# A change to a kernel

A Trainium2 kernel in Tile. Each change is traced through the code before it is run; then its result is given, and at the end why.

## The inputs

From the reference program:

~~~python
D_MODEL = 1024
BATCH = 1
SEQ = 512
DEPTH = 1
GRID_W = 64
CTX_LEN = 256
NA_HEADS = 8
NA_HEAD_DIM = 64
NA_WIN_ROWS = 8
NA_WIN_COLS = 16
GDN_HEADS = 4
GDN_HEAD_DIM = 128
GDN_CONV = 5
GDN_CHUNK = 64
D_FF = 2816
N_MOD = 9
ROPE_THETA = 10000.0
LN_EPS = 1e-6
NORM_EPS = 1e-6
DEEPNORM_ALPHA = (2 * DEPTH) ** 0.25
DEEPNORM_BETA = (8 * DEPTH) ** -0.25
NA_W = NA_HEADS * NA_HEAD_DIM
GDN_W = GDN_HEADS * GDN_HEAD_DIM
IN_SIZES = (NA_W, NA_W, NA_W, 3 * GDN_W, GDN_W, 2 * GDN_HEADS, 2 * GDN_HEADS, D_MODEL, D_MODEL)
kernel_name = 'hybrid_natten_gdn_macaron_dit_layer'
_drawn_inputs = setup_inputs
def setup_inputs(seed: int = 0) -> dict:
    key = jax.random.key(seed)
    ks = jax.random.split(key, 22)
    f32 = jnp.float32
    def nrm(k, shape, scale=1.0):
        return jax.random.normal(k, shape, f32) * scale
    n_in = sum(IN_SIZES)
    dt = jnp.exp(jax.random.uniform(ks[14], (DEPTH, 2, GDN_HEADS), f32, math.log(1e-3), math.log(1e-1)))
    return {
        'x': nrm(ks[0], (BATCH, SEQ, D_MODEL)),
        'c': nrm(ks[1], (BATCH, D_MODEL)),
        'ctx': nrm(ks[2], (BATCH, CTX_LEN, D_MODEL)),
        'c_ctx': nrm(ks[3], (D_MODEL,)),
        'w_ada': nrm(ks[4], (DEPTH, D_MODEL, N_MOD * D_MODEL), 0.5 * D_MODEL ** -0.5),
        'b_ada': nrm(ks[5], (DEPTH, N_MOD * D_MODEL), 0.02),
        'ln_g': 1.0 + nrm(ks[6], (DEPTH, 3, D_MODEL), 0.02),
        'ln_b': nrm(ks[7], (DEPTH, 3, D_MODEL), 0.02),
        'ffn1_w_in': nrm(ks[8], (DEPTH, D_MODEL, 2 * D_FF), D_MODEL ** -0.5),
        'ffn1_w_out': nrm(ks[9], (DEPTH, D_FF, D_MODEL), DEEPNORM_BETA * D_FF ** -0.5),
        'w_in': nrm(ks[10], (DEPTH, D_MODEL, n_in), D_MODEL ** -0.5),
        'na_rpb': nrm(ks[11], (DEPTH, NA_HEADS, 2 * NA_WIN_ROWS - 1, 2 * NA_WIN_COLS - 1), 0.1),
        'gdn_conv_w': nrm(ks[12], (DEPTH, GDN_CONV, 3 * GDN_W), GDN_CONV ** -0.5),
        'gdn_a_log': jnp.log(jax.random.uniform(ks[13], (DEPTH, 2, GDN_HEADS), f32, 1.0, 16.0)),
        'gdn_dt_bias': dt + jnp.log(-jnp.expm1(-dt)),
        'gdn_norm_w': 1.0 + nrm(ks[15], (DEPTH, GDN_HEAD_DIM), 0.02),
        'w_pa': nrm(ks[16], (DEPTH, NA_W, D_MODEL), NA_W ** -0.5),
        'w_pb': nrm(ks[17], (DEPTH, GDN_W, D_MODEL), GDN_W ** -0.5),
        'w_o': nrm(ks[18], (DEPTH, D_MODEL, D_MODEL), DEEPNORM_BETA * D_MODEL ** -0.5),
        'ffn2_w_in': nrm(ks[19], (DEPTH, D_MODEL, 2 * D_FF), D_MODEL ** -0.5),
        'ffn2_w_out': nrm(ks[20], (DEPTH, D_FF, D_MODEL), DEEPNORM_BETA * D_FF ** -0.5),
    }
def setup_inputs(seed=0):
    import zlib
    import numpy as np
    out = dict(_drawn_inputs(seed))
    spreads = {}
    factors = {'ctx': 5.743,
     'c_ctx': 3.452,
     'b_ada': 7.221,
     'na_rpb': 8.0,
     'gdn_a_log': 5.941,
     'gdn_dt_bias': 3.325,
     'gdn_norm_w': 8.0}
    for name, (base, spread) in spreads.items():
        noise = np.random.default_rng([zlib.crc32(name.encode()), seed]).standard_normal(out[name].shape)
        drawn = base * np.exp(spread * noise) if base else spread * noise
        out[name] = __import__('jax').numpy.asarray(drawn.astype(out[name].dtype))
    for name, factor in factors.items():
        out[name] = (out[name] * factor).astype(out[name].dtype)
    return out
~~~

## The kernel

This version passes the check below. Parts that the changes do not touch are left out, as marked.

~~~python
import math
from contextlib import ExitStack
import numpy as np
import concourse.bass as bass
import concourse.tile as tile
from concourse import mybir
F32 = mybir.dt.float32
F32R = mybir.dt.float32r
AF = mybir.ActivationFunctionType
ALU = mybir.AluOpType
AX = mybir.AxisListType.X
PSUM = bass.MemoryType.PSUM
DRAM = bass.MemoryType.DRAM
P = 128
D = 1024
KT = D // P
NX = 512
NCT = 256
NF = 22
HF = NF // 2
EPS = 1e-6
ALPHA = 2.0 ** 0.25
NEG = -1.0e30
NA_C0 = (0, 8, 24, 32)
# ... lines 25 to 27 left out
C_ID = 0
# ... lines 29 to 40 left out
    tiles, idx = [], {}
# ... lines 42 to 46 left out
WIN_COLS, WIN_IDX = _win_index()
def body(ctx, tc, I, out, dbg=None):
    nc = tc.nc
    V, S, G, T = nc.vector, nc.scalar, nc.gpsimd, nc.tensor
    dbg = dbg or {}
    def pool(name, side="left", space=None):
        kw = dict(name=name, bufs=1, reuse_waits="tile")
        if space is not None:
            kw["space"] = space
        else:
            kw["side"] = side
        g = tc.tile_pool(**kw)
        st = ExitStack()
        p = st.enter_context(g)
        return p, st.close
    uid = [0]
    def tl(p, shape, tag, bufs=1, dt=F32):
        uid[0] += 1
        return p.tile(list(shape), dt, name=f"{tag}_{uid[0]}", tag=tag, bufs=bufs)
# ... lines 66 to 70 left out
    ident = cst[:, C_ID:C_ID + P]
# ... lines 72 to 77 left out
    def rsqrt_eps(sp, src, n, scale=None):
# ... lines 79 to 93 left out
    def ln_norm(sp, dst, src, act=False, eng=V):
        mv, rs = ln_stats(sp, src)
        if act:
            nb = tl(sp, [P, 1], "nb", 4)
            V.scalar_tensor_tensor(nb[:], mv[:, 0:1], -1.0, rs[:], op0=ALU.mult, op1=ALU.mult)
            S.activation(dst, src[:], AF.Identity, bias=nb[:, 0:1], scale=rs[:, 0:1])
        else:
            eng.tensor_scalar(dst, src[:], mv[:, 0:1], rs[:, 0:1], op0=ALU.subtract, op1=ALU.mult)
    def split(src, hi, lo, eng=None):
        S.copy(hi, src)
        V.tensor_tensor(lo, src, hi.bitcast(F32), ALU.subtract)
    def to_u(tp, pp, xn, uh, ul, c0, scale, shift, bufs=1, tag="ps", pb=8):
        u32 = tl(tp, [P, KT, P], "u32", bufs)
        for hb in range(2):
            ps = tl(pp, [P, 4, P], tag, pb)
            for q in range(4):
                k = hb * 4 + q
                T.transpose(ps[:, q, :], xn[:, k * P:(k + 1) * P], ident)
            for q in range(4):
                k = hb * 4 + q
                S.activation(u32[:, k, :], ps[:, q, :], AF.Identity, bias=shift[:, k:k + 1], scale=scale[:, k:k + 1])
        split(u32[:], uh[:, :, c0:c0 + P], ul[:, :, c0:c0 + P])
    class Stream:
        def __init__(self, wp, srcs, bufs, ahead):
            self.wp, self.srcs, self.bufs, self.ahead = wp, list(srcs), bufs, ahead
            self.q, self.i, self.extra = [], 0, {}
        def fill(self, n):
            while len(self.q) < n and self.i < len(self.srcs):
                src, p, bufs = self.srcs[self.i], self.wp, self.bufs
                if isinstance(src, tuple):
                    if src[1] not in self.extra:
# ... lines 125 to 135 stand in the diff
            self.fill((self.ahead if ahead is None else ahead) + 1)
            return self.q.pop(0)
    def mm3(ps, wh, wl, uh, ul, nk=KT, kw=P):
        for k in range(nk):
            a, b = wh[:, k * kw:k * kw + P], wl[:, k * kw:k * kw + P]
# ... lines 141 to 147 stand in the diff
            hh, hl = hs[i]
            first, last = done[t] == 0, done[t] == len(hs) - 1
            done[t] += 1
            sl = slice(t * P, (t + 1) * P)
            for d in range(2):
                T.matmul(banks[t][d][:], hh[:, sl], wh[:, d * 512:(d + 1) * 512], start=first, stop=False)
            for d in range(2):
# ... lines 155 to 168 stand in the diff
            tail = [(i, ws.get(0)) for i in range(n - kl, n)]
            for t in range(ntt):
                for i, w in tail:
                    one(i, t, *w)
        return banks, tail
    def bcast_cols(pp, dst, cols, scale):
        for hb in range(2):
            ps = tl(pp, [P, 512], "ps", 8)
            for q in range(4):
                k = hb * 4 + q
                T.transpose(ps[:, q * P:(q + 1) * P], cols[:, k:k + 1].broadcast_to([P, P]), ident)
            S.activation(dst[:, hb * 512:(hb + 1) * 512], ps[:], AF.Copy, scale=scale)
    def load_ln(p, i):
        g = tl(p, [P, D], "lng")
        b = tl(p, [P, D], "lnb")
        nc.sync.dma_start(g[:], I["ln_g"][i:i + 1, :].broadcast_to([P, D]))
        nc.sync.dma_start(b[:], I["ln_b"][i:i + 1, :].broadcast_to([P, D]))
        return g, b
    def post_ln(sp, t, g, b):
        mv, rs = ln_stats(sp, t)
        V.scalar_tensor_tensor(t[:], t[:], mv[:, 0:1], g[:], op0=ALU.subtract, op1=ALU.mult)
        V.scalar_tensor_tensor(t[:], t[:], rs[:, 0:1], b[:], op0=ALU.mult, op1=ALU.add)
    def ffn_unit(tp, pp, A, B, uh, ul, n, hh, hl):
        pa = tl(pp, [P, n], "ps", 8)
        pb = tl(pp, [P, n], "ps", 8)
        mm3(pa[:], A[0], A[1], uh, ul)
        mm3(pb[:], B[0], B[1], uh, ul)
        glu(tp, pa, pb, n, hh, hl)
# ... lines 197 to 201 left out
    def dot_cols(tp, raw, crow, col, c):
        pr = tl(tp, [P, D], "adap")
# ... lines 204 to 209 left out
    def ada_gen(tp, wp, crow):
        for sec in range(2, 9):
            which = [(0, colx)] + ([(1, colc)] if sec < 5 else [])
            sl = slice(sec * 8, sec * 8 + 8)
            for k in range(KT):
                raw = tl(wp, [P, D], "wr", 3)
# ... lines 216 to 225 left out
    wp, close_wp = pool("w1")
# ... lines 227 to 229 left out
    uxh = tl(up, [P, KT, NX], "uxh", 1, F32R)
    uxl = tl(up, [P, KT, NX], "uxl", 1, F32R)
    uch = tl(up, [P, KT, NCT], "uch", 1, F32R)
    ucl = tl(up, [P, KT, NCT], "ucl", 1, F32R)
    def rows(w, ks):
        return [w[k * P:(k + 1) * P, :] for k in ks]
# ... lines 236 to 238 left out
    tp, close_tp = pool("t1")
# ... lines 240 to 245 left out
    def modulate_k(pp, kind, k):
        w, col, uh, ul, n = (0, colx, uxh, uxl, NX) if kind == "x" else (1, colc, uch, ucl, NCT)
        for sec in range(2):
            raw = tl(wp, [P, D], "wr", 3)
# ... lines 250 to 254 left out
        ps = tl(pp, [P, n], "ps", PSB[0])
# ... lines 256 to 280 left out
    w0, acc0 = [], []
    def start_f(f):
        for j in range(2):
            raw = tl(wp, [P, D], "wr", 3)
            nc.sync.dma_start(raw[:], I["up1"][2 * f + j])
            if 2 * f + j < 3:
                hi, lo = tl(wp, [P, D], "wh", 3, F32R)[:], tl(wp, [P, D], "wl", 3, F32R)[:]
            else:
                hi, lo = [tl(hxp, [P, 2, NX], "hx", HF, F32R)[:].rearrange("p a n -> p (a n)") for _ in range(2)]
# ... lines 290 to 293 left out
        (wh, wl), ps, sl = w0[i], acc0[i][:], slice(k * P, (k + 1) * P)
# ... lines 295 to 304 left out
    hx, hc = [], []
# ... lines 306 to 310 left out
    pp, close_pp = pool("pp1", space=PSUM)
    ws = Stream(wp, order1(), 3, 1)
# ... lines 313 to 323 left out
        for _ in range(n):
            next(ada, None)
    accx = [tl(ap_, [P, D], f"ax{t}") for t in range(4)]
# ... lines 327 to 331 left out
    def up_phase(hx, hc, fs):
        for f in fs:
            A, B = ws.get(), ws.get()
# ... lines 335 to 341 left out
    gp, close_gp = pool("g1")
    for kind, n, hs, acc, col in (("x", 4, hx, accx, colx), ("c", 2, hc, accc, colc)):
        g = tl(gp, [P, D], "g")
        bcast_cols(pp, g, secs(col, 2), 0.5)
        banks, tail = down(pp, ws, hs, n, 2 if kind == "x" else 0, tail if kind == "c" else ())
        for t in range(n):
            xr = tl(gp, [P, D], "xr", 1)
            nc.sync.dma_start(xr[:], tok_src(kind, t))
            for d in range(2):
                sl = slice(d * 512, (d + 1) * 512)
# ... lines 352 to 354 left out
    hx, hc = up_phase([], [], range(HF, NF))
    for _ in ada:
# ... lines 357 to 359 left out
    lp, close_lp = pool("l1")
    gx = tl(lp, [P, D], "g")
    bcast_cols(pp, gx, secs(colx, 2), 0.5)
    x1d = tl(dp, [4, P, D], "x1d")
    def evac1(p, banks, acc, out, g):
        for t in range(len(banks)):
            for d in range(2):
                sl = slice(d * 512, (d + 1) * 512)
# ... lines 368 to 370 left out
    def finish1(p, pp, kind, t, h, lng, lnb, uh, ul, tag="ps", pb=8):
        col = colx if kind == "x" else colc
        post_ln(p, h, lng, lnb)
        if kind == "x":
            nc.sync.dma_start(x1d[t], h[:])
        if f"x1{kind}" in dbg:
            nc.sync.dma_start(dbg[f"x1{kind}"][t * P:(t + 1) * P, :], h[:])
        y = tl(p, [P, D], "y1", 2)
        ln_norm(p, y[:], h, act=True)
        to_u(p, pp, y, uh, ul, t * P, secs(col, 4), secs(col, 3), 1, tag, pb)
    wp2, close_wp2 = pool("w1b")
    ws.extra["tail"] = (wp2, 4)
    bx, tail = down(pp, ws, hx, 4, KL1)
    close_hxp()
    ux, close_ux = pool("u2x", "right")
    uc, close_uc = pool("u2c", "right")
    fc, close_fc = pool("fc", "right")
    uxh = tl(ux, [P, KT, NX], "uxh", 1, F32R)
    uxl = tl(ux, [P, KT, NX], "uxl", 1, F32R)
    uch = tl(uc, [P, KT, NCT], "uch", 1, F32R)
# ... lines 391 to 399 stand in the diff
    evac1(lp, bc, accc, x1c, gc)
    close_wp2()
    close_lp()
    close_hcp()
    close_ap()
    close_wp()
    close_pp()
    pm, close_pm = pool("pm", space=PSUM)
    pg, close_pg = pool("pg", space=PSUM)
    wp, close_wp = pool("w2")
    WB = 2
    PMB = [3]
    mp, close_mp = pool("m2")
    kc = tl(mp, [P, 4, NCT], "kc")
    vc = tl(mp, [P, 2, 512], "vc")
    obd = tl(dp, [4, P, NX], "obd")
# ... lines 416 to 431 stand in the diff
        return ws.get()
    def win_x(w, halves=1):
        px = tl(pm, [P, NX], "pm", PMB[0])
        n = NX // halves
        for i in range(halves):
            mm3(px[:, i * n:(i + 1) * n], w[0], w[1], uxh[:, :, i * n:(i + 1) * n], uxl[:, :, i * n:(i + 1) * n])
        return px
    def win_c(w):
# ... lines 440 to 445 stand in the diff
    beta = tl(gd, [P, 2, 6, 4], "beta")
    gcum = tl(gd, [P, 2, 6, 4], "gcum")
    eg = tl(gd, [P, 2, 6, 4], "eg")
    neg = tl(gd, [P, 2, 6, 4], "neg")
    egt = tl(gd, [P, 2, 6, 4], "egt")
    etg = tl(gd, [P, 2, 6, 4], "etg")
    ktok = [tl(gd, [P, 6, P], "ktok", 4) for _ in range(4)]
# ... lines 453 to 458 stand in the diff
    aex = tl(ga_, [P, 8], "aex")
    nc.sync.dma_start(aex[:], I["a_log"].broadcast_to([P, 8]))
    cw = tl(ga_, [P, 12, 5], "cw")
# ... lines 462 to 468 stand in the diff
    def decay():
        wh, wl = win_w("ab", 0)
        abT = tl(ga_, [P, 772], "convc", 2)
        px = win_x((wh, wl))
        S.copy(abT[0:16, NCT:NCT + NX], px[0:16, :])
        pc = win_c((wh, wl))
        S.copy(abT[0:16, 0:NCT], pc[0:16, :])
        ps = tl(pg, [P, 2, 6, 16], "pg", 5)
        for d, ch in enumerate((FWD_CH, BWD_CH)):
            for s in range(6):
                T.transpose(ps[:, d, s, :], abT[0:16, ch[s] * P:(ch[s] + 1) * P], ident[0:16, 0:16])
        ta = tl(ga_, [P, 2, 6, 4], "ta")
        for d in range(2):
            S.activation(beta[:, d], ps[:, d, :, 8 + 4 * d:12 + 4 * d], AF.Exp, scale=-1.0)
            V.tensor_tensor(ta[:, d], ps[:, d, :, 4 * d:4 * d + 4], dtb[:, None, 4 * d:4 * d + 4].to_broadcast([P, 6, 4]), ALU.add)
# ... lines 484 to 507 left out
        ps = tl(pg, [P, 2, 24], "pg", 5)
        for d, c in enumerate((C_U, C_L)):
            T.matmul(ps[:, d, :], cst[:, c:c + P], ta[:, d].rearrange("p s h -> p (s h)"), start=True, stop=True)
        V.tensor_copy(gcum[:].rearrange(fl), ps[:])
        ps = tl(pg, [P, 2, 24], "pg", 5)
        for d, c in enumerate((C_SL, C_SF)):
            T.matmul(ps[:, d, :], cst[:, c:c + P], gcum[:, d].rearrange("p s h -> p (s h)"), start=True, stop=True)
        S.activation(egt[:].rearrange(fl), ps[:], AF.Exp)
        V.tensor_tensor(etg[:].rearrange(fl), ps[:], gcum[:].rearrange(fl), ALU.subtract)
        S.activation(etg[:], etg[:], AF.Exp)
        S.activation(eg[:], gcum[:], AF.Exp)
        V.tensor_scalar(neg[:], eg[:], -1.0, None, op0=ALU.mult)
# ... lines 520 to 526 stand in the diff
            S.copy(R[:, 2:258], pc[:])
        S.copy(R[:, 262:774], px[:])
        S.activation(C[:, lo:], R[:, lo:772], AF.Copy, scale=cw[:, j, 0:1])
        for i in range(1, 5):
            V.scalar_tensor_tensor(C[:, lo:], R[:, lo + i:772 + i], cw[:, j, i:i + 1], C[:, lo:], op0=ALU.mult, op1=ALU.add)
        S.activation(C[:, lo:], C[:, lo:], AF.Silu)
        return C
    def to_tok(C, lo, n):
        ps = tl(pg, [P, n, P], "pg", 5)
        for t in range(n):
            T.transpose(ps[:, t, :], C[:, lo + t * P:lo + (t + 1) * P], ident)
        return ps
    def l2n(ps, dst, n):
        sq = tl(ga_, [P, 4, P], "sq", 2)
        S.activation(sq[:, 0:n], ps[:], AF.Square)
        ss = tl(ga_, [P, 4], "ss", 2)
        V.tensor_reduce(ss[:, 0:n], sq[:, 0:n], AX, ALU.add)
        rs = rsqrt_eps(ga_, ss[:, 0:n], n)
        V.tensor_tensor(dst, ps[:], rs[:, :, None].to_broadcast([P, n, P]), ALU.mult)
    def rot(kn, dst):
        t1 = tl(ga_, [P, 4, P], "t1")
        t2 = tl(ga_, [P, 4, P], "t2")
        V.tensor_tensor(t1[:], kn[:], rope[:, 0], ALU.mult)
        kv = kn[:].rearrange("p t (a h f) -> p (t a) h f", a=2, h=2)
        sv = rope[:, 1].rearrange("p t (a h f) -> p (t a) h f", a=2, h=2)
        tv = t2[:].rearrange("p t (a h f) -> p (t a) h f", a=2, h=2)
# ... lines 553 to 618 stand in the diff
    pm, close_pm = pool("pmb", space=PSUM)
    pgq, close_pgq = pool("pgb", space=PSUM)
    PMB[0] = 2
    gq, close_gq = pool("gq")
    def mats_of(s):
        return [(0, FWD_CH[s], 0), (0, FWD_CH[s], 1), (1, BWD_CH[s], 0), (1, BWD_CH[s], 1)]
    def gram(p, s, bd, g):
        mats = mats_of(s)
        gr = tl(pgq, [P, 4, P], "pq", 2)
        for m, (d, c, i) in enumerate(mats):
            T.transpose(gr[:, m, :], gcum[:, d, s, 2 * p + i:2 * p + i + 1].broadcast_to([P, P]), ident)
        Dt = tl(gq, [P, 4, P], "Dt", 2)
        for m, (d, c, i) in enumerate(mats):
            msk = cst[:, (C_MF if d == 0 else C_MB):][:, 0:P]
            V.scalar_tensor_tensor(Dt[:, m], gr[:, m], gcum[:, d, s, 2 * p + i:2 * p + i + 1], msk, op0=ALU.subtract, op1=ALU.add)
# ... lines 634 to 649 left out
    def base_inverse(bd, rd):
        L = tl(gq, [P, 32, 32], "L")
# ... lines 652 to 657 left out
        for q in range(4):
            dst = tr[32 * q:32 * q + 32] if q < 2 else L[32 * q:32 * q + 32]
# ... lines 660 to 674 left out
    Tts = [tl(gq, [P, 4, P], f"Tt{i}") for i in range(4)]
    for t in T6s + Tts:
        G.memset(t[:], 0.0)
    inv_n = [0]
    def inverse(g, rd, Bt):
        T0 = tl(gq, [P, 4, 32], "T0", 2)
        T1 = tl(gq, [P, 4, 32], "T1", 2)
        for dst, m in ((T1, 0), (T0, 2)):
            nc.sync.dma_start(dst[:, m:m + 2], bass.AP(rd.tensor, rd.offset + (g + 4 * m) * 4096, [[32, P], [4 * 4096, 2], [1, 32]]))
        fl = lambda t, m: t[:, m:m + 2].rearrange("p m c -> p (m c)")
        V.transpose(fl(T0, 0), fl(T1, 0))
        V.transpose(fl(T1, 2), fl(T0, 2))
        blk = [slice(32 * b, 32 * b + 32) for b in range(4)]
        T6, Tt = T6s[inv_n[0] % 2], Tts[inv_n[0] % 4]
        inv_n[0] += 1
        sysm = lambda b: slice(0, 2) if b % 2 else slice(2, 4)
        for b, r in enumerate(blk):
            o = 32 * (b % 2)
            G.tensor_copy(T6[r, :, o:o + 32], T0[r])
            G.tensor_copy(Tt[r, :, 32 * b:32 * b + 32], T1[r])
        py = tl(pgq, [P, 2, 32], "pi", 2)
        for i in range(2):
            for b, r in enumerate(blk):
                q, m = blk[b ^ 1], i if b % 2 else 2 + i
                T.matmul(py[r, i, :], Bt[q, m, r], T0[q, m, :], start=True, stop=True, tile_position=(32 * (b ^ 1), 32 * b))
        Y = tl(gq, [P, 2, 32], "Y2", 2)
        V.tensor_copy(Y[:], py[:])
        p0 = tl(pgq, [P, 2, 32], "pi", 2)
        p1 = tl(pgq, [P, 2, 32], "pi", 2)
        for i in range(2):
            for b, r in enumerate(blk):
                m = i if b % 2 else 2 + i
                T.matmul(p0[r, i, :], T1[r, m, :], Y[r, i, :], start=True, stop=True, tile_position=(32 * b, 32 * b))
        for i in range(2):
            for b, r in enumerate(blk):
                m = i if b % 2 else 2 + i
                T.matmul(p1[blk[b ^ 1], i, :], Y[r, i, :], T1[r, m, :], start=True, stop=True, tile_position=(32 * b, 32 * (b ^ 1)))
# ... lines 712 to 716 left out
        hb = [slice(0, 64), slice(64, 128)]
        py = tl(pgq, [P, 2, 64], "pi", 2)
# ... lines 719 to 737 left out
    def scan_step(p, s, Tt, At, Sst):
# ... lines 739 to 751 left out
        pv = tl(pgq, [P, 4, P], "pc", 2)
        for m in range(4):
            T.matmul(pv[:, m, :], Tt[:, m], rs[m], start=True, stop=True)
        vn = tl(gq, [P, 4, P], "vn", 2)
# ... lines 756 to 770 left out
        if s >= 2:
# ... lines 772 to 782 left out
            else:
                V.tensor_tensor(ot[:], ot[:], o2[:], ALU.add)
                G.tensor_tensor(oacc[:, cf - 2], oacc[:, cf - 2], ot[:, 0:2], ALU.add)
                G.tensor_tensor(oacc[:, cb - 2], oacc[:, cb - 2], ot[:, 2:4], ALU.add)
        return Sn
    def gdn_out(p):
        oacc = oaccs[p]
        for t2 in range(2):
            o = oacc[:, 2 * t2:2 * t2 + 2].rearrange("p t i c -> p (t i) c")
            sq = tl(gq, [P, 4, P], "r", 2)
            S.activation(sq[:], o, AF.Square)
            ss = tl(gq, [P, 4], "ss", 2)
            V.tensor_reduce(ss[:], sq[:], AX, ALU.add)
            rs = rsqrt_eps(gq, ss[:], 4, 1.0 / 128.0)
            V.tensor_tensor(o, o, rs[:, :, None].to_broadcast([P, 4, P]), ALU.mult)
        for i in range(2):
            ps = tl(pgq, [P, 4, P], "pc", 2)
            for t in range(4):
                T.transpose(ps[:, t, :], oacc[:, t, i, :], ident)
            o = tl(gq, [P, NX], "otmp")
            S.activation(o[:], ps[:].rearrange("p t c -> p (t c)"), AF.Copy, scale=nw[:, 0:1])
            nc.sync.dma_start(obd[2 * p + i], o[:])
    Sst = [None, None]
    res, rds, inv = {}, {}, {}
    def grams(bi):
        bd = tl(dp, [16 * MSTR], f"bd{bi}")[:]
        rds[bi] = tl(dp, [64, 1024], f"rd{bi}")[:]
        for j in range(4):
            res[(bi, j)] = gram(j % 2, 2 * bi + j // 2, bd, j)
        return base_inverse(bd, rds[bi])
    def step(gen, n=8):
        for _ in range(n):
            next(gen, None)
# ... lines 816 to 843 left out
    scan_of(1, 2)
    scan_of(1, 3)
    inv_of(2, 2)
    inv_of(2, 3)
    for j in range(4):
# ... lines 849 to 866 stand in the diff
    close_gd()
    close_pgq()
# ... lines 869 to 962 stand in the diff
    close_pg()
    close_pm()
    pp, close_pp = pool("pp3", space=PSUM)
    wp, close_wp = pool("w3")
    x2p, close_x2p = pool("x2")
    x2 = [tl(x2p, [P, D], f"x2{t}") for t in range(4)]
    up, close_up = pool("u3")
    uxh = tl(up, [P, KT, NX], "uxh", 1, F32R)
    uxl = tl(up, [P, KT, NX], "uxl", 1, F32R)
    lp, close_lp = pool("l3")
    gx = tl(lp, [P, D], "gx")
    bcast_cols(pp, gx, secs(colx, 5), 0.5)
    lng, lnb = load_ln(lp, 1)
    ws = Stream(wp, rows(I["w_o"], range(KT)), 5, 2)
    banks, _ = down(pp, ws, [(yh[:, k], yl[:, k]) for k in range(KT)], 4, 4)
    for t in range(4):
        xr = tl(lp, [P, D], "xr", 2)
        nc.sync.dma_start(xr[:], x1d[t])
        h = x2[t]
        for d in range(2):
            sl = slice(d * 512, (d + 1) * 512)
            V.tensor_tensor(h[:, sl], banks[t][d][:], gx[:, sl], ALU.mult)
        V.scalar_tensor_tensor(h[:], xr[:], ALPHA, h[:], op0=ALU.mult, op1=ALU.add)
        post_ln(lp, h, lng, lnb)
        if "x2" in dbg:
            nc.sync.dma_start(dbg["x2"][t * P:(t + 1) * P, :], h[:])
        y = tl(lp, [P, D], "y1", 2)
        ln_norm(lp, y[:], h)
        to_u(lp, pp, y, uxh, uxl, t * P, secs(colx, 7), secs(colx, 6), 1)
    close_lp()
    close_yp()
    hp2, close_hp2 = pool("h2", "right")
    tp, close_tp = pool("t2")
    hs = []
    ws = Stream(wp, [I["up2"][i] for i in range(2 * NF)] + rows(I["dn2"], range(NF)), 5, 2)
    for f in range(NF):
        A, B = ws.get(), ws.get()
        h = (tl(hp2, [P, NX], "hh", NF, F32R), tl(hp2, [P, NX], "hl", NF, F32R))
        if f < 2:
            for i in range(2):
                sl = slice(256 * i, 256 * i + 256)
                ffn_unit(tp, pp, A, B, uxh[:, :, sl], uxl[:, :, sl], 256, h[0][:, sl], h[1][:, sl])
        else:
            ffn_unit(tp, pp, A, B, uxh, uxl, NX, *h)
        hs.append(h)
    close_tp()
    close_up()
    lp, close_lp = pool("l4")
    gx = tl(lp, [P, D], "gx")
    bcast_cols(pp, gx, secs(colx, 8), 0.5)
    lng, lnb = load_ln(lp, 2)
    banks, _ = down(pp, ws, hs, 4, 4)
    for t in range(4):
        h = tl(lp, [P, D], "h4", 2)
        for d in range(2):
            sl = slice(d * 512, (d + 1) * 512)
            V.tensor_tensor(h[:, sl], banks[t][d][:], gx[:, sl], ALU.mult)
        V.scalar_tensor_tensor(h[:], x2[t][:], ALPHA, h[:], op0=ALU.mult, op1=ALU.add)
        post_ln(lp, h, lng, lnb)
        nc.sync.dma_start(out[t * P:(t + 1) * P, :], h[:])
    close_lp()
    close_hp2()
    close_x2p()
    close_wp()
    close_pp()
    close_dp()
    close_cp()
def _consts():
    i = np.arange(P)
    c = np.zeros((P, C_N), np.float32)
    c[:, C_ID:C_ID + P] = np.eye(P)
    c[:, C_ONE:C_ONE + P] = 1.0
    c[:, C_U:C_U + P] = i[:, None] <= i[None, :]
    c[:, C_L:C_L + P] = i[:, None] >= i[None, :]
    c[:, C_MF:C_MF + P] = np.where(i[:, None] <= i[None, :], 0.0, NEG)
    c[:, C_MB:C_MB + P] = np.where(i[:, None] >= i[None, :], 0.0, NEG)
    c[P - 1, C_SL:C_SL + P] = 1.0
    c[0, C_SF:C_SF + P] = 1.0
    r, q = (i % 32)[:, None], np.arange(32)[None, :]
# ... lines 1042 to 1045 left out
def _rope():
# ... lines 1047 to 1051 left out
    C = np.stack([cos, cos], 2).reshape(NX, P)
# ... lines 1053 to 1055 left out
def _mtiles(w):
    K, N = w.shape
    return w.reshape(K // P, P, N // P, P).transpose(2, 1, 0, 3).reshape(N // P, P, K)
# ... lines 1059 to 1069 left out
def layout(inputs):
# ... lines 1071 to 1081 left out
    for n, k in (("up1", "ffn1_w_in"), ("up2", "ffn2_w_in")):
        t = _mtiles(g[k][0])
        a[n] = np.stack([t[:NF], t[NF:]], 1).reshape(2 * NF, P, D)
    a["dn1"] = g["ffn1_w_out"][0]
    a["dn2"] = g["ffn2_w_out"][0]
    w = g["w_in"][0]
    cols = np.concatenate([np.arange(c, c + P) for c in WIN_COLS])
    a["win"] = _mtiles(w[:, cols])
    ab = np.zeros((D, P), np.float32)
    ab[:, :16] = w[:, SEC["ab"]:SEC["ab"] + 16]
    a["wab"] = _mtiles(ab)[0]
    a["conv_w"] = g["gdn_conv_w"][0].reshape(5, 12, P).transpose(2, 1, 0)
    a["a_log"] = g["gdn_a_log"][0].reshape(1, 8)
# ... lines 1095 to 1101 stand in the diff
    import concourse.bacc as _bacc
    from concourse.bass_utils import run_bass_kernel_spmd as _run
    nc = _bacc.Bacc("TRN2", target_bir_lowering=False, num_devices=1)
    arrays, I = {}, {}
    for name, a in layout(inputs).items():
        arrays[f"in_{name}_dram"] = a
        I[name] = nc.dram_tensor(f"in_{name}_dram", a.shape, mybir.dt.from_np(a.dtype), kind="ExternalInput").ap()
    out = nc.dram_tensor("out_0_dram", (NX, D), F32, kind="ExternalOutput").ap()
    with tile.TileContext(nc) as tc:
        with ExitStack() as ctx:
            body(ctx, tc, I, out)
    r = _run(nc, [arrays], core_ids=[0])
    return r.results[0]["out_0_dram"].reshape(1, NX, D)
~~~

## The check

Each version is built for the chip and then run in the instruction-level simulator with its race detector on. The run must end, and the outputs must be finite and agree with the reference within bounds. A version can fail by a data race, a semaphore race, a deadlock, NaN or inf, wrong values, a read of memory that it has not written, or a refusal by the build. The simulator fills memory that was never written with NaN and refuses most reads of bytes that still belong to an earlier tile. Tile gives a tile its slot at its first write; tiles of one tag take their slots in the order in which the code first writes them, while other ready work may be reordered; a deadlock over slots is found when the kernel is built. The race detector takes semaphore waits and drains, with what follows from them, as order. Queue order serves between TensorE's matmuls and transposes, except in the row-tile case below; on another engine it does not order a compute instruction's write after an earlier compute instruction's read, whatever the distance. It also counts as data races, when nothing orders them, two engines on one PSUM bank and 32-partition quadrant, reads included; two matmuls from different row tiles of one tiling mode into one bank and quadrant; and two Pool instructions in which different Q7 cores both read or both write the same 16 partitions, the cores being counted from each operand's start partition. A wait on an engine's compute instruction covers its earlier compute instructions. Most reads of SBUF or PSUM bytes last written under another tensor's name are refused, padding included.

## Change 1, to the kernel above

~~~diff
--- before.py
+++ after.py
@@ -125,11 +125,12 @@
                         return
                     p, bufs = self.extra[src[1]]
                     src = src[0]
+                n = src.shape[-1]
                 raw = tl(self.wp, [P, D], "wr", min(self.bufs, 3))
-                nc.sync.dma_start(raw[:], src)
+                nc.sync.dma_start(raw[:, 0:n], src)
                 hi = tl(p, [P, D], "wh", bufs, F32R)
                 lo = tl(p, [P, D], "wl", bufs, F32R)
-                split(raw[:], hi[:], lo[:])
+                split(raw[:, 0:n], hi[:, 0:n], lo[:, 0:n])
                 self.q.append((hi, lo))
                 self.i += 1
         def get(self, ahead=None):
@@ -141,7 +142,7 @@
             T.matmul(ps, a, uh[:, k, :], start=(k == 0), stop=False)
             T.matmul(ps, a, ul[:, k, :], start=False, stop=False)
             T.matmul(ps, b, uh[:, k, :], start=False, stop=(k == nk - 1))
-    def down(pp, ws, hs, ntt, kl, pre=()):
+    def down(pp, ws, hs, ntt, kl, pre=(), between=None):
         banks = [[tl(pp, [P, 512], "ps", 8) for _ in range(2)] for _ in range(ntt)]
         done = [0] * ntt
         def one(i, t, wh, wl):
@@ -155,14 +156,13 @@
                 T.matmul(banks[t][d][:], hh[:, sl], wl[:, d * 512:(d + 1) * 512], start=False, stop=False)
             for d in range(2):
                 T.matmul(banks[t][d][:], hl[:, sl], wh[:, d * 512:(d + 1) * 512], start=False, stop=last)
-        for i, w in pre:
+        n = len(hs) - len(pre)
+        for j, (i, w) in enumerate(list(pre) + [(i, None) for i in range(n - kl)]):
+            w = w or ws.get()
             for t in range(ntt):
                 one(i, t, *w)
-        n = len(hs) - len(pre)
-        for i in range(n - kl):
-            w = ws.get()
-            for t in range(ntt):
-                one(i, t, *w)
+            if between:
+                between(j)
         tail = []
         if kl:
             ws.fill(kl)
@@ -391,9 +391,12 @@
     ucl = tl(uc, [P, KT, NCT], "ucl", 1, F32R)
     lng, lnb = load_ln(fc, 0)
     evac1(lp, bx, accx, accx, gx)
-    bc, _ = down(pp, ws, hc, 2, 0, tail)
-    for t in range(4):
-        finish1(fc, pp, "x", t, accx[t], lng, lnb, uxh, uxl)
+    def between(j):
+        if j in FIN1:
+            t = FIN1.index(j)
+            finish1(fc, pp, "x", t, accx[t], lng, lnb, uxh, uxl)
+    FIN1 = (0, 2, 5, 8)
+    bc, _ = down(pp, ws, hc, 2, 0, tail, between)
     x1c = [tl(fc, [P, D], f"x1c{t}") for t in range(2)]
     gc = tl(lp, [P, D], "g")
     bcast_cols(pp, gc, secs(colc, 2), 0.5)
@@ -416,16 +419,17 @@
     zd = tl(dp, [4, P, NX], "zd")
     gad = tl(dp, [8, P, NX], "gad")
     gbd = tl(dp, [8, P, NX], "gbd")
-    order = []
+    order = [("z", m) for m in range(4)]
     for h in range(4):
         order += [("k", h), ("v", h), ("q", h), ("ka", h), ("va", h)]
     order += [("ab", 0)]
-    order += [("z", m) for m in range(4)]
     for m in range(8):
         order += [("ga", m), ("gb", m)]
     for m in range(4):
         order += [("qa", m), ("ka", m), ("va", m)]
-    ws = Stream(wp, [I["wab"] if n == "ab" else I["win"][WIN_IDX[(n, m)]] for n, m in order], WB, 1)
+    order += [(n, m) for n in ("pb", "pa") for m in range(8)]
+    src = [I["wab"] if n == "ab" else I["w" + n][m] if n in ("pa", "pb") else I["win"][WIN_IDX[(n, m)]] for n, m in order]
+    ws = Stream(wp, [(w, "a") if j < 24 and j % 3 == 2 else w for j, w in enumerate(src)], WB, 2)
     names = iter(order)
     def win_w(name, m):
         assert next(names) == (name, m)
@@ -440,6 +444,13 @@
         pc = tl(pm, [P, NCT], "pm", PMB[0])
         mm3(pc[:], w[0], w[1], uch, ucl)
         return pc
+    def fill_spill(p, name, m, dst):
+        px = win_x(win_w(name, m))
+        t = tl(p, [P, NX], "spill", 2)
+        S.activation(t[:], px[:], AF.Tanh, scale=0.5)
+        if name == "z":
+            V.scalar_tensor_tensor(t[:], t[:], 1.0, px[:], op0=ALU.add, op1=ALU.mult)
+        nc.sync.dma_start(dst[m], t[:])
     gd, close_gd = pool("gd")
     nw = tl(gd, [P, 1], "nw")
     nc.sync.dma_start(nw[:], I["norm_w"])
@@ -453,6 +464,8 @@
     vtok = [tl(gd, [P, 6, P], "vtok", 4) for _ in range(4)]
     kT = [tl(gd, [P, 6, P], "kT", 4) for _ in range(4)]
     qT = [tl(gd, [P, 4, P], "qT", 4) for _ in range(4)]
+    wa_, close_wa = pool("w2a")
+    ws.extra["a"] = (wa_, 1)
     ga_, close_ga = pool("ga")
     dtb = tl(ga_, [P, 8], "dtb")
     nc.sync.dma_start(dtb[:], I["dt_bias"].broadcast_to([P, 8]))
@@ -462,7 +475,8 @@
     nc.sync.dma_start(cw[:], I["conv_w"])
     rope = tl(ga_, [P, 2, 4, P], "rope")
     nc.sync.dma_start(rope[:], I["rope"])
-    convr = [tl(ga_, [P, 776], f"convr{i}") for i in range(2)]
+    NR = 3
+    convr = [tl(ga_, [P, 776], f"convr{i}") for i in range(NR)]
     for t in convr:
         for a, b in ((0, 2), (258, 262), (774, 776)):
             G.memset(t[:, a:b], 0.0)
@@ -520,7 +534,7 @@
     cvn = [0]
     def conv(px, pc, j):
         C = tl(ga_, [P, 772], "convc", 2)
-        R = convr[cvn[0] % 2]
+        R = convr[cvn[0] % NR]
         cvn[0] += 1
         lo = 260 if pc is None else 0
         if pc is not None:
@@ -553,66 +567,70 @@
         V.tensor_tensor(tv[:, :, 0], kv[:, :, 1], sv[:, :, 0], ALU.mult)
         V.tensor_tensor(tv[:, :, 1], kv[:, :, 0], sv[:, :, 1], ALU.mult)
         G.tensor_tensor(dst, t1[:], t2[:], ALU.add)
-    def prep_k(C, h):
+    def unit_k(h):
+        w = win_w("k", h)
+        C = conv(win_x(w), win_c(w), 4 + h)
+        yield
         ps = to_tok(C, 0, 2)
         l2n(ps, ktok[h][:, 0:2], 2)
         ps = to_tok(C, 260, 4)
         kn = tl(ga_, [P, 4, P], "kn", 2)
         l2n(ps, kn[:], 4)
         rot(kn, ktok[h][:, 2:6])
+        yield
         for c0, n in ((0, 2), (2, 4)):
             ps = tl(pg, [P, n, P], "pg", 5)
             for t in range(n):
                 T.transpose(ps[:, t, :], ktok[h][:, c0 + t, :], ident)
             S.copy(kT[h][:, c0:c0 + n], ps[:])
-    def prep_v(C, h):
+    def unit_v(h):
+        w = win_w("v", h)
+        C = conv(win_x(w), win_c(w), 8 + h)
+        yield
         for c0, lo, n in ((0, 0, 2), (2, 260, 4)):
             ps = to_tok(C, lo, n)
             S.copy(vtok[h][:, c0:c0 + n], ps[:])
-    def prep_q(C, h):
+    def unit_q(h):
+        C = conv(win_x(win_w("q", h)), None, h)
+        yield
         ps = to_tok(C, 260, 4)
         kn = tl(ga_, [P, 4, P], "kn", 2)
         l2n(ps, kn[:], 4)
         rot(kn, kn[:])
+        yield
         ps = tl(pg, [P, 4, P], "pg", 5)
         for t in range(4):
             T.transpose(ps[:, t, :], kn[:, t, :], ident)
         S.activation(qT[h][:], ps[:], AF.Copy, scale=128.0 ** -0.5)
-    def fill_kc(m):
+    def unit_kc(m):
         pc = win_c(win_w("ka", m))
         S.copy(kc[:, m], pc[:])
-    def fill_vc(m):
+        yield
+    def unit_vc(m):
         pc = win_c(win_w("va", m))
         c = tl(ga_, [P, NCT], "vsc")
         S.copy(c[:], pc[:])
+        yield
         ps = tl(pg, [P, 2, P], "pg", 5)
         for q in range(2):
             T.transpose(ps[:, q, :], c[:, q * P:(q + 1) * P], ident)
         V.tensor_copy(vc[:, :, m * P:(m + 1) * P], ps[:])
-    def mix_k(w, px, h):
-        prep_k(conv(px, win_c(w), 4 + h), h)
-    def mix_v(w, px, h):
-        prep_v(conv(px, win_c(w), 8 + h), h)
-    wk = win_w("k", 0)
-    pk = win_x(wk)
-    wv = win_w("v", 0)
-    pv = win_x(wv)
+    for m in range(4):
+        fill_spill(ga_, "z", m, zd)
     for t in range(2):
         finish1(fc, pg, "c", t, x1c[t], lng, lnb, uch, ucl, "pg", 5)
-    mix_k(wk, pk, 0)
-    mix_v(wv, pv, 0)
     close_fc()
+    units = []
     for h in range(4):
-        if h:
-            w = win_w("k", h)
-            mix_k(w, win_x(w), h)
-            w = win_w("v", h)
-            mix_v(w, win_x(w), h)
-        prep_q(conv(win_x(win_w("q", h)), None, h), h)
-        fill_kc(h)
-        fill_vc(h)
+        units += [unit_k(h), unit_v(h), unit_q(h), unit_kc(h), unit_vc(h)]
+    for j in range(len(units) + 3):
+        for lag in (0, 1, 3):
+            if 0 <= j - lag < len(units):
+                next(units[j - lag], None)
     decay()
     close_ga()
+    close_wa()
+    ws.ahead = 1
     close_uc()
     close_pg()
     close_pm()
@@ -849,18 +867,9 @@
         scan_of(2, j)
     for p in range(2):
         gdn_out(p)
-    def fill_spill(name, m, dst):
-        px = win_x(win_w(name, m))
-        t = tl(gq, [P, NX], "spill", 2)
-        S.activation(t[:], px[:], AF.Tanh, scale=0.5)
-        if name == "z":
-            V.scalar_tensor_tensor(t[:], t[:], 1.0, px[:], op0=ALU.add, op1=ALU.mult)
-        nc.sync.dma_start(dst[m], t[:])
-    for m in range(4):
-        fill_spill("z", m, zd)
     for m in range(8):
-        fill_spill("ga", m, gad)
-        fill_spill("gb", m, gbd)
+        fill_spill(gq, "ga", m, gad)
+        fill_spill(gq, "gb", m, gbd)
     if "ob" in dbg:
         nc.sync.dma_start(dbg["ob"].rearrange("p m t -> m p t"), obd)
     close_gq()
@@ -869,94 +878,101 @@
     close_pm()
     pm, close_pm = pool("pmc", space=PSUM)
     pg, close_pg = pool("pgc", space=PSUM)
-    PMB[0] = 3
+    PMB[0] = 2
     np_, close_npj = pool("nproj")
-    ka = tl(np_, [P, 4, NX], "ka")
-    qa = tl(np_, [P, 4, 4, P], "qa")
-    vw = tl(np_, [P, 4, 2, 512], "vw")
-    oa = tl(np_, [P, 4, NX], "oa")
-    for m in range(4):
+    oah = tl(np_, [P, 4, NX], "oah", 1, F32R)
+    oal = tl(np_, [P, 4, NX], "oal", 1, F32R)
+    obh = tl(np_, [P, 4, NX], "obh", 1, F32R)
+    obl = tl(np_, [P, 4, NX], "obl", 1, F32R)
+    yb = tl(np_, [P, KT, NX], "yb")
+    def att_proj(m):
         px = win_x(win_w("qa", m))
-        S.activation(qa[:, m].rearrange("p b (r c) -> p r b c", c=16), px[:].rearrange("p (r b c) -> p r b c", b=4, c=16), AF.Copy, scale=0.125)
+        qa = tl(np_, [P, 4, P], "qa", 2)
+        S.activation(qa[:].rearrange("p b (r c) -> p r b c", c=16), px[:].rearrange("p (r b c) -> p r b c", b=4, c=16), AF.Copy, scale=0.125)
         px = win_x(win_w("ka", m))
-        S.copy(ka[:, m], px[:])
+        ka = tl(np_, [P, NX], "ka", 2)
+        S.copy(ka[:], px[:])
         px = win_x(win_w("va", m))
         w = tl(np_, [P, 4, 8, 32], "vst", 2)
         pv = px[:].rearrange("p (r c) -> p r c", c=64)
         for b in range(4):
             S.copy(w[:, b], pv[:, :, NA_C0[b]:NA_C0[b] + 32])
         wf = w[:].rearrange("p b r c -> p b (r c)")
+        vw = tl(np_, [P, 4, 2, P], "vw", 2)
         for hb in range(2):
-            ps = tl(pg, [P, 4, P], "pg", 5)
+            ps = tl(pg, [P, 4, P], "pt", 2)
             for q in range(4):
                 b, kt = hb * 2 + q // 2, q % 2
                 T.transpose(ps[:, q, :], wf[:, b, kt * P:(kt + 1) * P], ident)
-            V.tensor_copy(vw[:, hb * 2:hb * 2 + 2, :, m * P:(m + 1) * P].rearrange("p b k c -> p (b k) c"), ps[:])
-    npl, close_np = pool("nap")
-    for b in range(4):
-        bias = tl(npl, [P, 8, 256], "bias", 2)
-        nc.sync.dma_start(bias[:], I["na_bias"][(0, 1, 1, 2)[b]])
-        po = tl(pg, [P, 4, P], "pg", 5)
-        for h in range(8):
-            hp, r = h // 2, slice((h % 2) * 64, (h % 2) * 64 + 64)
-            tp_ = ((h % 2) * 64, 0)
-            ps = tl(pm, [P, 512], "pm", 3)
-            kx = ka[r, hp].rearrange("p (r c) -> p r c", c=64)[:, :, NA_C0[b]:NA_C0[b] + 32]
-            T.matmul(ps[:, 0:256], qa[r, hp, b], kx, start=True, stop=True, tile_position=tp_)
-            T.matmul(ps[:, 256:512], qa[r, hp, b], kc[r, hp], start=True, stop=True, tile_position=tp_)
-            V.tensor_tensor(ps[:, 0:256], ps[:, 0:256], bias[:, h], ALU.add)
-            nm = tl(npl, [P, 1], "nm", 4)
-            V.tensor_reduce(nm[:], ps[:], AX, ALU.max, negate=True)
-            pr = tl(npl, [P, 512], "pr", 3)
-            sm = tl(npl, [P, 1], "sm", 4)
-            S.activation(pr[:], ps[:], AF.Exp, bias=nm[:], accum_out=sm[:])
-            V.reciprocal(sm[:], sm[:])
-            V.tensor_scalar(pr[:], pr[:], sm[:], None, op0=ALU.mult)
-            pt = tl(pg, [P, 4, P], "pg", 5)
+            V.tensor_copy(vw[:, hb * 2:hb * 2 + 2].rearrange("p b k c -> p (b k) c"), ps[:])
+        bias = tl(np_, [P, 3, 2, 256], "bias", 2)
+        nc.sync.dma_start(bias[:], I["na_bias"][:, :, 2 * m:2 * m + 2, :].rearrange("t p h k -> p t h k"))
+        return qa, ka, vw, bias
+    def attend(m, qa, ka, vw, bias):
+        po = tl(pg, [P, 4, P], "po", 1)
+        for b in range(4):
+            pts = []
+            for i in range(2):
+                r = slice(i * 64, i * 64 + 64)
+                ps = tl(pg, [P, 512], "sc", 3)
+                kx = ka[r].rearrange("p (r c) -> p r c", c=64)[:, :, NA_C0[b]:NA_C0[b] + 32]
+                T.matmul(ps[:, 0:256], qa[r, b], kx, start=True, stop=True, tile_position=(i * 64, 0))
+                T.matmul(ps[:, 256:512], qa[r, b], kc[r, m], start=True, stop=True, tile_position=(i * 64, 0))
+                V.tensor_tensor(ps[:, 0:256], ps[:, 0:256], bias[:, (0, 1, 1, 2)[b], i], ALU.add)
+                nm = tl(np_, [P, 1], "nm", 4)
+                V.tensor_reduce(nm[:], ps[:], AX, ALU.max, negate=True)
+                pr = tl(np_, [P, 512], "pr", 3)
+                sm = tl(np_, [P, 1], "sm", 4)
+                S.activation(pr[:], ps[:], AF.Exp, bias=nm[:], accum_out=sm[:])
+                V.reciprocal(sm[:], sm[:])
+                V.tensor_scalar(pr[:], pr[:], sm[:], None, op0=ALU.mult)
+                pt = tl(pg, [P, 4, P], "pt", 2)
+                for q in range(4):
+                    T.transpose(pt[:, q, :], pr[:, q * P:(q + 1) * P], ident)
+                pT = tl(np_, [P, 4, P], "pT", 4)
+                S.copy(pT[:], pt[:])
+                pts.append(pT)
             for q in range(4):
-                T.transpose(pt[:, q, :], pr[:, q * P:(q + 1) * P], ident)
-            pT = tl(npl, [P, 4, P], "pT", 3)
-            S.copy(pT[:], pt[:])
-            f = slice(h * 64, h * 64 + 64)
-            for q in range(4):
-                vv = vw[:, b, q, f] if q < 2 else vc[:, q - 2, f]
-                T.matmul(po[r, hp, :], vv, pT[:, q, :], start=(q == 0), stop=(q == 3), tile_position=(0, (h % 2) * 64))
-        V.tensor_copy(oa[:].rearrange("p m (r b c) -> p m r b c", b=4, c=16)[:, :, :, b, :],
-                      po[:].rearrange("p m (r c) -> p m r c", c=16))
-    if "oa" in dbg:
-        nc.sync.dma_start(dbg["oa"], oa[:])
-    close_np()
+                for i, pT in enumerate(pts):
+                    f = slice(i * 64, i * 64 + 64)
+                    vv = vw[:, b, q, f] if q < 2 else vc[:, q - 2, m * P + i * 64:m * P + i * 64 + 64]
+                    T.matmul(po[f, b, :], vv, pT[:, q, :], start=(q == 0), stop=(q == 3), tile_position=(0, i * 64))
+        oa = tl(np_, [P, NX], "oa", 2)
+        V.tensor_copy(oa[:].rearrange("p (r b c) -> p r b c", b=4, c=16), po[:].rearrange("p b (r c) -> p r b c", c=16))
+        if "oa" in dbg:
+            nc.sync.dma_start(dbg["oa"][:, m], oa[:])
+        split(oa[:], oah[:, m], oal[:, m])
+    ready = att_proj(0)
+    for m in range(4):
+        ob = tl(np_, [P, NX], "ob", 2)
+        nc.sync.dma_start(ob[:], obd[m])
+        z = tl(np_, [P, NX], "z", 2)
+        nc.sync.dma_start(z[:], zd[m])
+        V.scalar_tensor_tensor(ob[:], z[:], 0.5, ob[:], op0=ALU.mult, op1=ALU.mult)
+        split(ob[:], obh[:, m], obl[:, m])
+    for m in range(4):
+        attend(m, *ready)
+        if m < 3:
+            ready = att_proj(m + 1)
+    def gated(name, gd, m, oh, ol):
+        wh, wl = win_w(name, m)
+        gt = tl(np_, [P, NX], "gt", 2)
+        nc.sync.dma_start(gt[:], gd[m])
+        ps = tl(pm, [P, NX], "pm", PMB[0])
+        mm3(ps[:], wh, wl, oh, ol, 4)
+        return gt, ps
+    for m in range(8):
+        gt, ps = gated("pb", gbd, m, obh, obl)
+        V.scalar_tensor_tensor(yb[:, m], gt[:], 1.0, ps[:], op0=ALU.add, op1=ALU.mult)
     close_ux()
     yp, close_yp = pool("yp", "right")
     yh = tl(yp, [P, KT, NX], "yh", 1, F32R)
     yl = tl(yp, [P, KT, NX], "yl", 1, F32R)
-    gp, close_gp = pool("merge")
-    oah = tl(gp, [P, 4, NX], "oah", 1, F32R)
-    oal = tl(gp, [P, 4, NX], "oal", 1, F32R)
-    ob = tl(gp, [P, 4, NX], "ob")
-    nc.sync.dma_start(ob[:], obd.rearrange("m p t -> p m t"))
-    obh = tl(gp, [P, 4, NX], "obh", 1, F32R)
-    obl = tl(gp, [P, 4, NX], "obl", 1, F32R)
-    split(oa[:], oah[:], oal[:])
-    for m in range(4):
-        z = tl(gp, [P, NX], "z", 2)
-        nc.sync.dma_start(z[:], zd[m])
-        V.scalar_tensor_tensor(ob[:, m], z[:], 0.5, ob[:, m], op0=ALU.mult, op1=ALU.mult)
-    split(ob[:], obh[:], obl[:])
-    ws = Stream(wp, [I["wpab"][m] for m in range(8)], WB, 1)
     for m in range(8):
-        wh, wl = ws.get()
-        ys = []
-        for j, (oh, ol, gd) in enumerate(((oah, oal, gad), (obh, obl, gbd))):
-            gt = tl(gp, [P, NX], f"gt{j}", 2)
-            nc.sync.dma_start(gt[:], gd[m])
-            ps = tl(pm, [P, NX], "pm", PMB[0])
-            mm3(ps[:], wh[:, j * 512:(j + 1) * 512], wl[:, j * 512:(j + 1) * 512], oh, ol, 4)
-            V.scalar_tensor_tensor(gt[:], gt[:], 1.0, ps[:], op0=ALU.add, op1=ALU.mult)
-            ys.append(gt)
-        V.tensor_tensor(ys[0][:], ys[0][:], ys[1][:], ALU.add)
-        split(ys[0][:], yh[:, m], yl[:, m])
-    close_gp()
+        gt, ps = gated("pa", gad, m, oah, oal)
+        V.scalar_tensor_tensor(gt[:], gt[:], 1.0, ps[:], op0=ALU.add, op1=ALU.mult)
+        V.tensor_tensor(yb[:, m], yb[:, m], gt[:], ALU.add)
+        split(yb[:, m], yh[:, m], yl[:, m])
     close_npj()
     close_mp()
     close_wp()
@@ -1095,7 +1111,8 @@
     a["dt_bias"] = g["gdn_dt_bias"][0].reshape(1, 8)
     a["norm_w"] = g["gdn_norm_w"][0].reshape(P, 1)
     a["na_bias"] = _na_bias(g["na_rpb"][0])
-    a["wpab"] = np.concatenate([_mtiles(g["w_pa"][0]), _mtiles(g["w_pb"][0])], -1)
+    a["wpa"] = _mtiles(g["w_pa"][0])
+    a["wpb"] = _mtiles(g["w_pb"][0])
     a["w_o"] = g["w_o"][0]
     return {k: np.ascontiguousarray(v) for k, v in a.items()}
 def kernel(**inputs):
~~~

### Trace

1. Hunks in order.
 - `Stream.fill`: width `n = src.shape[-1]`; `raw`, `hi`, `lo` filled only over 0:n.
 - `down`: `pre` and the streamed steps become one loop, with a `between(j)` hook.
 - c-side `down`: `finish1` for x runs at j in `FIN1`; tag "ps", 8 banks.
 - `order`: z first, pb/pa appended; `ahead` 2; every third of the first 24 weights goes to an extra pool "a".
 - `fill_spill` moves up and takes a pool; new pool `wa_`; three `convr`.
 - `prep_*`/`mix_*` become generators run at lags 0, 1, 3; the z spill moves ahead of them.
 - Attention goes per head pair m; PSUM tags "pt" 2, "sc" 3, "po" 1, "pm" 2; new tiles `yb`, `qa`, `ka`, `vw`, `bias`.
 - Merge: pb pass, `close_ux`, pa pass; `wpab` becomes `wpa` and `wpb`.

2. `Stream.fill`. The tuple is unpacked before `n` is taken. Normal weights have n = 1024. `_mtiles` of a 512x1024 matrix gives [8,128,512], so `wpa[m]` has n = 512. `mm3(..., 4)` reads columns 0 to 511, exactly those that `split` wrote. No unwritten column is read.

3. `down`. For the c call `hc` has 11 entries (f = 11..21), and `pre` holds KL1 of them. With kl = 0 the list has KL1 + (11 - KL1) = 11 items, j = 0..10. FIN1 (0, 2, 5, 8) therefore all occur, each t once. `w = w or ws.get()` tests a tuple, which is true when present. For calls without `between`, order and counts are the old ones.

4. PSUM in that call. At j = 0 both t write, so all four `bc` banks take slots before the first `finish1`. Each `finish1` takes two "ps" tiles from the other four. Could slots run out while `bc` stays open? The `to_u` tiles are released by their ACTIVATEs, which do not need `bc`; slots come from a free pool. The earlier code also made eight such tiles before `evac1(lp, bc, ...)`. Matmul groups of `bc` lie in banks other than the transposes', so a transpose that clears bits cannot harm them.

5. Data for the moved `finish1`: `accx[t]` is written by `evac1(lp, bx, accx, accx, gx)` above it, and `lng, lnb` are loaded before it. `x1c` comes later and is not needed for x.

6. Weight order. Indices: z 0-3, units 4-23, ab 24, ga/gb 25-40, qa/ka/va 41-52, pb 53-60, pa 61-68. The driver starts unit j at lag 0, so `win_w` is called k, v, q, ka, va per h; `decay` takes ab. Later calls are ga, gb, then qa, ka, va per m, then all pb, all pa. `assert next(names)` holds throughout.

7. Weight slots, "w2" two and "a" one. `get()` for j fills to j+2.
 - j = 0: 0 and 1 in w2, 2 in a.
 - j = 1: 3 takes the slot of 0, already consumed.
 - j = 3: 5 takes the a slot of 2.
 - j = 22: 24 takes that of 21. j = 23: 25 takes that of 22.
 - j = 24: 26 is filled while 24 and 25 are still queued, which would want three w2 slots.

8. Is j = 24 a deadlock? The split of 26 needs a slot released by 24, whose readers are `win_x((wh, wl))` and `win_c((wh, wl))` in `decay`, later in the code. Those matmuls need `uxh`, `uch`, "pm" banks and weight 24, already split; the "pm" banks are emptied by `S.copy` into `abT`. None of that depends on 26. Other ready work may pass a blocked first write, so 24 is released and 26 proceeds. The raw slot of 24 is freed by its own split. After `ws.ahead = 1` the queue holds 25 and 26, and get(25) fills nothing. The excess costs time only.

9. `ws.extra["a"]` is set before the first `get`, and the last "a" weight is 23, consumed before `close_wa()`. Left pools close ga, then wa, in stack order.

10. Generators. `convc` has two slots: unit j allocates C at lag 0, unit j-1 reads its own at lag 1 in the same trip, so unit j+1 finds the slot of j-1 free. `kn`: q of head h makes it at j = 5h+3 and reads it last at 5h+5; the next k makes one at 5h+6. `vsc` is written at 5h+4, read at 5h+5. Longest unit: first, lag-1 and lag-3 segments; the driver reaches j = 22, so unit 19's last segment runs. In q, C[:, 0:260] stays unwritten and `to_tok(C, 260, 4)` never reads it. The memsets give pads of all three `convr`.

11. z first: it needs only `uxh/uxl`, finished in the pp1 phase. `uch` is completed by the two c `finish1` calls before unit 0's `win_c`. `zd` is written well before `z` is loaded.

12. Space at that phase, bytes per partition: ux 32768, uc 16384, fc about 29200; w2 24576, m2 8192, gd about 46240, wa 8192. ga: rope 4096, convr 9312, convc 6208, spill 4096, kn 4096, sq 4096, t1 and t2 4096, vsc 1024, small tiles near 1300, about 38300. Sum about 203850. Constants and columns come to roughly 5000, some defined in omitted lines, giving about 208900 against the roughly 208 KiB the Trainium skill gives as usable. That fits on visible lines; the omitted tiles prevent an exact total.

13. Attention space: four 8192 splits, yb 16384, qa 4096, ka 4096, vst 8192, vw 8192, bias 12288, pr 6144, pT 8192, four pairs 16384: about 117 KB. With w2, m2, ux and constants about 188 KB. PSUM is 2 + 2 + 1 + 3 = 8 banks.

14. Score matmuls: the two row tiles (0,0) and (64,0) go to different "sc" tiles, hence different banks; a slot is reused only after the readers of its tile. No cross-row-tile conflict arises.

15. `po`: for one b, groups i = 0 and i = 1 interleave over q in one bank. Does one `start` clear the other's bits? The Trainium skill's PSUM page says clearing is per bank and written quadrant; `po[f, b, :]` writes partitions 0-63 or 64-127, so the quadrants are disjoint. Across b the earlier group is complete, and clearing leaves data. Both are column tiles with the same rows.

16. Indices: head h = 2m+i; `vw` column i*64, `vc` column m*128+i*64 = h*64, bias h slice 2m:2m+2 with type (0,1,1,2)[b]. The bias DMA has matching [128,3,2,256] shapes. `oa` regains (r b c) order from `po` (b, r c). Values match the old ones.

17. Merge: pb uses `obh/obl` and `gbd`, pa uses `oah/oal` and `gad`; `yb` is written before the addition. `ux` has no reader after the last `va`, so `yp` may take its place. VectorE operands contain at most one PSUM tensor.

18. No fault follows from the printed lines. The riskiest new access is the over-deep fill of weight 26; `px = win_x((wh, wl))` and `pc = win_c((wh, wl))`, which need only weight 24, close it. The residual doubt is the tight SBUF total of step 12. The forecast is that the version passes.

Verdict before the run: it passes the check (chance of passing: 84 in 100).

### Result

The version deadlocked.

~~~text
DeadlockException: Deadlock detected!
Tile xr_562_2635 (needed by I-2636, InstDMACopy from kernel.py::349) is waiting for a slot of tag 'xr' of pool 'g1' (bufs=1); all of that tag's slots are held by xr_561_2629.
Tile ps_414_1244 (needed by I-1246, InstMatmult from kernel.py::142) is waiting for a slot of tag 'ps' of pool 'pp1' (bufs=8); all of that tag's slots are held by ps_377_1095, ps_383_1112, ps_389_1129, ps_392_1137, ps_393_1138, ps_399_1202, ps_405_1219, ps_411_1236.
Tile wh_149_588 (needed by I-590, InstTensorCopy from kernel.py::103) is waiting for a slot of tag 'wh' of pool 'w1' (bufs=3); all of that tag's slots are held by wh_140_570, wh_143_576, wh_146_582.
Tile wr_157_604 (needed by I-605, InstDMACopy from kernel.py::130) is waiting for a slot of tag 'wr' of pool 'w1' (bufs=3); all of that tag's slots are held by wr_148_586, wr_151_592, wr_154_598.
If the tiles on a line above must be live at the same time, raise bufs= for their tag or give some of them another tag.
  line 1127, in kernel: with tile.TileContext(nc) as tc:
~~~

## Trying a fix

The `wh` line is the origin: `wh_149_588` of pool `w1` wants a fourth slot beside `wh_140_570`, `wh_143_576` and `wh_146_582`. On its own line, `wr_157_604` waits behind `wr_148_586`, `wr_151_592` and `wr_154_598`. The steps of three are `wr`, `wh`, `wl` created by `fill` with no consumer between. Added `n = src.shape[-1]` overwrites the parameter tested by `while len(self.q) < n`: a request for two becomes 1024, so filling runs on until the sources or an unregistered tuple stop it. Later splits wait for early weights whose matmuls come after them; `ps_414_1244` and `xr_562_2635` wait further down, likely behind these weights. The width needs its own name in every stream. More buffers could not serve the runaway fill. No other printed helper overwrites its count this way.

~~~diff
--- before.py
+++ after.py
@@ -126,10 +126,10 @@
                     p, bufs = self.extra[src[1]]
                     src = src[0]
-                n = src.shape[-1]
+                width = src.shape[-1]
                 raw = tl(self.wp, [P, D], "wr", min(self.bufs, 3))
-                nc.sync.dma_start(raw[:, 0:n], src)
+                nc.sync.dma_start(raw[:, 0:width], src)
                 hi = tl(p, [P, D], "wh", bufs, F32R)
                 lo = tl(p, [P, D], "wl", bufs, F32R)
-                split(raw[:, 0:n], hi[:, 0:n], lo[:, 0:n])
+                split(raw[:, 0:width], hi[:, 0:width], lo[:, 0:width])
                 self.q.append((hi, lo))
                 self.i += 1
~~~

With `width` separate, `fill` again stops at the requested queue length, two for a plain `get()` of the first stream, while pa and pb weights keep their 512-column loads. The patch adds no tile and no bytes. What remains is what the deadlock hid: the fill of weight 26 before weight 24 is consumed. It has a ready path, so a pass is likelier than not. Chance of passing: 84 in 100.

The patched version passed the check.

The pass confirms the name clash: with `width` apart from `n`, the build orders the whole kernel and the values agree; it was not run on a chip. The patch cures the fault and gives up nothing of the change. That `ps_414_1244` and `xr_562_2635` wait behind the weights was a guess at left-out lines. No hunk was tested alone, and no other printed place needs mending.

## Why change 1 failed

The rule that decides is Python's: a parameter and a local of one function are one variable, and `while` reads it anew on each trip. Without its limit the loop asks for `wh` slots far ahead of the matmuls that would free them, and for `wr` slots ahead of the splits that wait for those, and by the check's rule every later first write of those tags waits behind the blocked one. A small excess can still be placed when the reader that frees the slot depends on nothing behind the blocked write, as for weight 26. Here the build reports a deadlock; how it closes through `ps` and the earlier weights lies partly in left-out lines. Before the change the loop never assigned `n`, so each call stopped at the queue length that it asked for.

On a chip. The build stops while the instructions are being ordered, so no program exists and nothing reaches a chip.

The trace in hindsight. Step 2 stopped short. It rightly found that "The tuple is unpacked before `n` is taken" and that the columns match, but it never asked what else `n` names in that function. The condition `while len(self.q) < n` stands in the printed kernel above the hunk. One trip by hand gives a limit of 2 before the first weight and 1024 after it.

Step 7 is false for the version that ran: "`get()` for j fills to j+2" assumes the limit survives the loop. Step 8 builds on that base, so the fill of weight 26 was taken for the only excess. Those counts hold once the limit is restored, and the pass of the patched version agrees with step 8 that this fill does not deadlock. Step 9 does not rest on them and stands.

Step 4 asked about `ps` slots only inside `down` and did not consider an earlier `get` that draws weights without its limit. Step 18 named weight 26 as the riskiest access, which was not the place that failed. Its sentence "No fault follows from the printed lines" was false, since the parameter, the loop condition and the new assignment are all printed. Its other doubt, the SBUF total of step 12, did not stop the patched version.

To carry over. When a change assigns a name in a function, check it against every other use of that name there, parameters and loop conditions included. If the assignment stands in a loop, run two trips by hand. In a prefetch loop a lost limit queues tiles ahead of the readers that free their slots.
